# A change to a kernel

A Trainium2 kernel in raw Bass. Each change is traced through the code before it is run; then its result is given, and at the end why.

## The inputs

From the reference program:

~~~python
D_MODEL = 1024
BATCH = 1
SEQ = 1024
DEPTH = 2
ML_HEADS = 4
ML_DK = 64
ML_DV = 128
ML_CHUNK = 64
CONV_K = 4
GLA_HEADS = 4
GLA_DK = 64
GLA_DV = 128
GLA_CHUNK = 64
GLA_LOWRANK = 16
GLA_TAU = 16.0
ML_QK_W = ML_HEADS * ML_DK
ML_V_W = ML_HEADS * ML_DV
GLA_QK_W = GLA_HEADS * GLA_DK
GLA_V_W = GLA_HEADS * GLA_DV
AB_SPLITS = (2 * ML_QK_W, ML_V_W, ML_V_W, ML_HEADS, ML_HEADS, GLA_QK_W, GLA_QK_W, GLA_V_W, GLA_V_W, GLA_LOWRANK)
AB_IN = sum(AB_SPLITS)
AB_OUT = ML_V_W + GLA_V_W
SWA_Q_HEADS = 16
SWA_KV_HEADS = 2
SWA_HEAD_DIM = 64
SWA_GROUP = SWA_Q_HEADS // SWA_KV_HEADS
WINDOW = 128
ROT_DIM = SWA_HEAD_DIM // 4
ROPE_THETA = 500000.0
QKV_W = (SWA_Q_HEADS + 2 * SWA_KV_HEADS) * SWA_HEAD_DIM
N_GROUPS = 4
EXPERTS_PER_GROUP = 8
N_EXPERTS = N_GROUPS * EXPERTS_PER_GROUP
TOP_K = 2
D_FF_EXPERT = 512
MOE_BLOCK = 128
EPS = 1e-6
kernel_name = "hybrid_mlstm_gla_swa_hmoe"
F32 = jnp.float32
~~~

The reference program's inputs, by name, type and shape:

~~~text
x: float32 [1, 1024, 1024]
positions: int32 [1, 1024]
mix_norm: float32 [2, 1024]
ffn_norm: float32 [2, 1024]
final_norm: float32 [1024]
ab_w_in: float32 [1, 1024, 3096]
ab_conv_w: float32 [1, 4, 512]
ab_conv_b: float32 [1, 512]
ml_igate_b: float32 [1, 4]
ml_fgate_b: float32 [1, 4]
ml_head_norm: float32 [1, 512]
gla_w_lr_up: float32 [1, 16, 256]
gla_gate_b: float32 [1, 256]
gla_head_norm: float32 [1, 512]
ab_w_out: float32 [1, 1024, 1024]
swa_w_qkv: float32 [1, 1024, 1280]
swa_b_qkv: float32 [1, 1280]
swa_sinks: float32 [1, 16]
swa_w_o: float32 [1, 1024, 1024]
swa_b_o: float32 [1, 1024]
router_group_w: float32 [2, 1024, 4]
router_group_b: float32 [2, 4]
router_expert_w: float32 [2, 1024, 32]
router_expert_b: float32 [2, 32]
expert_w_gate: float32 [2, 32, 1024, 512]
expert_w_up: float32 [2, 32, 1024, 512]
expert_w_down: float32 [2, 32, 512, 1024]
~~~

## The kernel

This version passes the check below. Parts that the changes do not touch are left out, as marked.

~~~python
from contextlib import ExitStack
import concourse.bass as bass
from concourse import mybir
F32 = mybir.dt.float32
F32R = mybir.dt.float32r
I32 = mybir.dt.int32
U32 = mybir.dt.uint32
ALU = mybir.AluOpType
ACT = mybir.ActivationFunctionType
AX = mybir.AxisListType
ds = bass.ds
P = 128
BANK = 512
EPS = 1e-6
NEG = -1e30
ML_HEADS, GLA_HEADS, DK, DV = 4, 4, 64, 128
# ... lines 17 to 20 left out
Q_HEADS, KV_HEADS, HEAD_DIM, WINDOW = 16, 2, 64, 128
ROT = HEAD_DIM // 4
ROPE_THETA = 500000.0
N_GROUPS, PER_GROUP, TOP_K = 4, 8, 2
N_EXPERTS = N_GROUPS * PER_GROUP
# ... lines 26 to 52 left out
LEVELS = 1024 // P
TABLE = LEVELS * N_EXPERTS
# ... lines 55 to 60 left out
        self.late, self.levels = mem.sb("late", [P, 2, 8]), mem.sb("levels", [1, 1], I32)
# ... lines 62 to 67 left out
        self.both = x[:, 768:1024].rearrange("p (t e) -> p t e", t=8)
# ... lines 69 to 97 left out
        last = v.memset(logits[:, 0, 4:36], 0.0)
    else:
        last = v.tensor_tensor(logits[:, t, 4:36], logits[:, t - 1, 4:36], R.both[:, t - 1], ALU.add)
    return last
def rank_tokens(mm, c, R, logits, t, ranks):
    mm(ranks, c["tri_strict"][:], R.both[:, t], start=True, stop=False)
    return mm(ranks, c["ones"][:], logits[:, t, 4:36], start=False, stop=True)
def take_ranks(v, R, t, ranks):
    return v.tensor_tensor(R.work, R.hot[:, t % 2], bc(ranks, 1, 2), ALU.mult)
# ... lines 107 to 121 left out
        last = v.tensor_scalar(R.slot_hot[:, k], c["iota"][:], R.slot[:, k:k + 1], None, ALU.is_equal)
    return last
def enter_tokens(mm, R, entered):
    for k in range(2):
        last = mm(entered, R.slot_hot[:, k], R.block_hot[:, k].rearrange("p l n -> p (l n)"), start=(k == 0), stop=(k == 1))
    return last
def take_entries(v, R, t, entered):
    if t == 0:
        return v.tensor_copy(R.made, entered)
    return v.tensor_tensor(R.made, R.made, entered, ALU.add)
# ... lines 132 to 148 left out
def split_tensor(mem, name, shape):
# ... lines 150 to 165 left out
def experts(nc, keeper, c, A, layer, R, logits, weight, u_rows, y_rows, raw, raw_ready, over, after, ahead):
    E, UNITS, RAW, SPLIT = N_EXPERTS, 12, len(raw), 4
# ... lines 168 to 183 left out
        (last_hi, last_lo), hot = split_tensor(mem, "last", [P, 1024]), mem.sb("hot", [P, 8, P], F32R)
# ... lines 185 to 188 left out
        late, w_last, token, tokens, w_slot = mem.sb("late", [P, 2, 8]), mem.sb("w_last", [P, 8]), mem.sb("token", [P, 1]), mem.sb("tokens", [P, 8]), mem.sb("w_slot", [P, 1])
# ... lines 190 to 270 left out
                    last = nc.tensor.transpose(x_turned[:, k], x_rows[j][:, k * P:(k + 1) * P], c["ident"][:])
# ... lines 272 to 300 left out
                    last = nc.tensor.transpose(hid_turned[:, k], hid[:, k * P:(k + 1) * P], c["ident"][:])
# ... lines 302 to 313 left out
                    last = nc.tensor.transpose(x_turned[:, k], x_rows[0][:, k * P:(k + 1) * P], c["ident"][:])
# ... lines 315 to 448 left out
                v.tensor_tensor(last_parts[:].rearrange("p (t n) -> p t n", t=8), bc(c["ident"][:], 1, 8), bc(w_last[:], 2, P), ALU.mult)\
# ... lines 450 to 512 left out
def experts_over(nc, keeper, c, A, layer, R, u_rows, y_rows):
# ... lines 514 to 517 left out
    with ExitStack() as ctx:
# ... lines 519 to 530 left out
        def each_block(engine, body, first=None, last=None):
            count = engine.value_load(R.levels[0:1, 0:1], min_val=0, max_val=LEVELS - 1)
# ... lines 533 to 573 left out
                    last = nc.tensor.transpose(x_turned[:, k], x_rows[:, k * P:(k + 1) * P], c["ident"][:])
# ... lines 575 to 583 left out
                    last = nc.tensor.transpose(hid_turned[:, k], hid[:, k * P:(k + 1) * P], c["ident"][:])
# ... lines 585 to 614 left out
def load_first_units(sp, A, layer, raw, raw_ready, slots=range(6)):
    for m, (name, e) in enumerate((("expert_w_gate", 0), ("expert_w_up", 0), ("expert_w_gate", 1))):
        src = A[name][layer, e].rearrange("(p a k) n -> a p k n", p=P, a=2)
        for half in range(2):
# ... lines 619 to 700 left out
        part = c["swa_add"][:, slot]
# ... lines 702 to 712 left out
def layer0(nc, c, A, h, row_loads, const_loads, logits, router, gate_rows, u_rows, R, raw_ring, ring_ready, ahead):
    T, SLOTS, RAW, UNITS = 8, 3, 3, 9
    with ExitStack() as ctx:
# ... lines 716 to 737 left out
        slots = mem.sb("slots", [P, SLOTS, 1024])
        scratch = mem.sb("scratch", [P, 1024])
        s_odd = [mem.sb(f"s_odd{j}", [P, 2, DV]) for j in range(2)]
        o_hi, o_lo = split_tensor(mem, "o", [P, 8, P])
        gain_row, r_cols = mem.sb("gain_row", [P, 1024]), mem.sb("r_cols", [P, 8, P])
# ... lines 743 to 754 left out
        chunks = lambda x: x.rearrange("p (k n) -> p k n", n=P)
# ... lines 756 to 767 left out
        root, scale, square = mem.sb("root", [P, T]), mem.sb("scale", [P, T]), mem.sb("square", [P, DV])
        pairs = [mem.ps(f"pair{j}", [P, 1024]) for j in range(4)]
        bank = lambda n: pairs[n // 2][:, (n % 2) * BANK:(n % 2 + 1) * BANK]
# ... lines 771 to 779 stand in the diff
                 "u_hi_made", "u_lo_made", "small_made", "small_copied", "unit_hi_made", "unit_lo_made", "unit_done", "made", "taken", "gated",
# ... lines 781 to 783 left out
                 "scores_even", "scored", "prob_made", "prob_turned", "prob_copied", "att_masked", "k_end_made", "k_turned", "k_rows_made", "k_end_copied",
# ... lines 785 to 791 stand in the diff
        w_in = A["ab_w_in"][0].rearrange("(k p) n -> k p n", p=P)
# ... lines 793 to 801 left out
        with nc.Block() as block:
            @block.sync
            def _(sp):
                for dst, src in row_loads:
                    sp.dma_start(dst, src).then_inc(s["rows_ready"], 16)
# ... lines 807 to 868 left out
            def _(pool):
# ... lines 870 to 885 left out
                g.tensor_tensor(shifted[:].rearrange("p t h s -> p (t h) s"), bc(c["ident"][:], 1, 32),
                                bc(r[:].rearrange("p t h -> p (t h)"), 2, P), ALU.mult).then_inc(s["diag_made"], 1)
                pool.wait_ge(s["z_logged"], 1)
                pool.wait_ge(s["z_min"], 4)
                g.tensor_tensor(alpha_flat, alpha_flat, z_log, ALU.subtract).then_inc(s["la_made"], 1)
# ... lines 891 to 911 left out
                g.tensor_tensor(router[:], router[:], bc(c["ffn_gain0"], 2, 36), ALU.mult).then_inc(s["router_scaled"], 1)
                for t in range(3, T):
                    end_keys(t)
                pool.wait_ge(s["o_made"], 2 * T)
# ... lines 916 to 921 stand in the diff
                pool.wait_ge(stored[2], 32)
# ... lines 923 to 925 left out
            def _(pe):
                mm = nc.tensor.matmul
                pe.wait_ge(s["filled"], 1)
                def turn_x(t):
# ... lines 930 to 932 left out
                    for k in range(8):
                        last = nc.tensor.transpose(x_turned[t % 2][:, k], rows[t % 2][:, k * P:(k + 1) * P], c["ident"][:])
                    last.then_inc(s["turned_u"], 1)
                def small_product(half):
                    out = bank((2, 4)[half])[0:40]
# ... lines 938 to 978 left out
                        last = nc.tensor.transpose(bank(5)[:, 8 * t:8 * t + 8], if_cols[:, span(t)], c["ident"][32:40, 32:40])
# ... lines 980 to 1033 left out
                        nc.tensor.transpose(C_[:, a * P:(a + 1) * P], qk[:, 2 + a, span(t)], c["ident"][:])
                    for a in range(2):
                        last = nc.tensor.transpose(C_[:, 256 + a * P:256 + (a + 1) * P], k_end[t % 2][:, a], c["ident"][:])
                    last.then_inc(s["k_turned"], 1)
                def turn_prob(t):
                    pe.wait_ge(s["prob_made"], t + 1)
                    for head in range(4):
                        last = nc.tensor.transpose(AB[:, head * P:(head + 1) * P], prob[:, head * P:(head + 1) * P], c["ident"][:])
                    last.then_inc(s["prob_turned"], 1)
                def states(t, low):
# ... lines 1044 to 1069 left out
                def ml_intra(t):
                    pe.wait_ge(s["prob_copied"], t + 1)
                    for head in range(4):
                        last = mm(AB[:, head * DV:(head + 1) * DV], prob_t[:, head * P:(head + 1) * P], value(t, 0, head * DV, (head + 1) * DV), start=True, stop=True)
                    last.then_inc(s["ml_made"], 1)
                def gla(t, half):
                    if half == 0:
                        pe.wait_ge(s["s_odd_made"], t + 1)
                        pe.wait_ge(s["att_masked"], t + 1)
                        for head in range(4):
                            mm(G24[:, head * DV:(head + 1) * DV], att[:, head * P:(head + 1) * P], value(t, 1, head * DV, (head + 1) * DV),
# ... lines 1081 to 1084 left out
                    for chunk, from_state in ((0, s_even[t % 2]), (1, s_odd[t % 2])):
                        for a in range(2):
                            head = 2 * a + half
                            last = mm(G24[GLA_CHUNK * chunk:GLA_CHUNK * (chunk + 1), head * DV:(head + 1) * DV],
                                      gqk[part, a, P * t + GLA_CHUNK * chunk:P * t + GLA_CHUNK * (chunk + 1)], from_state[part, a],
                                      start=False, stop=(chunk == 1 and head == 3), skip_group_check=True)
                    last.then_inc(s[("gla_even", "gla_made")[half]], 1)
                def turn_out(u, half):
# ... lines 1093 to 1130 stand in the diff
                        pe.wait_ge(s["router_scaled"], 1)
# ... lines 1132 to 1219 stand in the diff
                    if t + 1 < T:
                        scores(t + 1, 0)
                    between(t, 6)
# ... lines 1223 to 1228 stand in the diff
                for t in range(1, 4):
                    turn_x(t)
                small_product(0)
                pe.wait_ge(s["by_channel_made"], 1)
                for g in range(22):
# ... lines 1234 to 1261 left out
                        sum_alpha(2 * (g - 6))
                        sum_alpha(2 * (g - 6) + 1)
# ... lines 1264 to 1271 stand in the diff
                for t in range(T):
                    act.dma_start(h[:, t], x_tiles[t]).then_inc(x_ready[t], 16)
                act.wait_ge(s["filled"], 1)
                def x_root(t):
# ... lines 1276 to 1278 left out
                    a.activation(root[:, t:t + 1], c["sums"][:, t:t + 1], ACT.Sqrt, bias=c["eps"][:], scale=1.0 / 1024).then_inc(s["rooted"], 1)
                def u_high(t):
                    act.wait_ge(s["turned_u"], t + 1)
                    a.activation(u_hi[:, t], x_turned[t % 2], ACT.Copy).then_inc(s["u_hi_made"], 1)
                def unit_high(i):
# ... lines 1284 to 1291 left out
                    a.activation(unit_hi[:, place(i)], raw[i % RAW][:], ACT.Copy, scale=c["mix_gain0"][:, i % 8:i % 8 + 1]).then_inc(s["unit_hi_made"], 1)
# ... lines 1293 to 1392 left out
                def copy_prob(t):
                    act.wait_ge(s["prob_turned"], t + 1)
                    if t >= 1:
                        act.wait_ge(s["ml_made"], t)
                    a.activation(prob_t[:], AB, ACT.Copy).then_inc(s["prob_copied"], 1)
# ... lines 1398 to 1400 left out
                def scale_ml(t):
                    act.wait_ge(s["comb_made"], t + 1)
                    for head in range(4):
                        x = value(t, 0, head * DV, (head + 1) * DV)
                        last = a.activation(x, x, ACT.Copy, scale=inv[:, t, head:head + 1], accum_out=mean[:, t, head:head + 1])
                    last.then_inc(s["ml_scaled"], 1)
                    act.drain()
                def copy_gla(t):
                    act.wait_ge(s["gla_made"], t + 1)
                    a.activation(value(t, 1, 0, BANK), G24, ACT.Copy).then_inc(s["gla_copied"], 1)
                    act.drain()
                def squares(t):
# ... lines 1413 to 1420 left out
                    a.activation(rstd[:, t], spread[:, t], ACT.Sqrt, bias=c["eps"][:], scale=1.0 / DV).then_inc(s["spread_done"], 1)
                def scale_outputs(t):
                    act.wait_ge(s["rstd_made"], t + 1)
                    for mixer in range(2):
                        for head in range(4):
                            x, factor = value(t, mixer, head * DV, (head + 1) * DV), rstd[:, t, 4 * mixer + head:4 * mixer + head + 1]
                            if mixer == 0:
                                last = a.activation(x, x, ACT.Identity, scale=factor, bias=shift[:, t, head:head + 1])
                            else:
                                last = a.activation(x, x, ACT.Copy, scale=factor)
# ... lines 1431 to 1439 stand in the diff
                    act.drain()
                    a.activation(root[:, u:u + 1], c["sums"][:, u:u + 1], ACT.Sqrt, bias=c["eps"][:], scale=1.0 / 1024).then_inc(s["h_rooted"], 1)
                def router_cols(u, half):
# ... lines 1443 to 1478 stand in the diff
                    a.activation(ahead.w_hi[u][:], raw_ring[u][:], ACT.Copy).then_inc(ahead.hi_ready, 1)
            @block.vector
            def _(dve):
                v = nc.vector
                flat = lambda x: x[:].rearrange("p t h -> p (t h)")
                def rows_of(t):
                    dve.wait_ge(s["rooted"], t + 1)
                    v.reciprocal(scale[:, t:t + 1], root[:, t:t + 1])
# ... lines 1487 to 1489 left out
                    v.tensor_scalar(rows[t % 2], h[:, t], scale[:, t:t + 1], None, ALU.mult).then_inc(s["rows_made"], 1)
                def u_low(t):
                    dve.wait_ge(s["u_hi_made"], t + 1)
                    v.tensor_tensor(u_lo[:, t], x_turned[t % 2], u_hi[:, t].bitcast(F32), ALU.subtract).then_inc(s["u_lo_made"], 1)
                def unit_low(i):
                    dve.wait_ge(s["unit_hi_made"], i + 1)
                    v.scalar_tensor_tensor(unit_lo[:, place(i)], raw[i % RAW][:], c["mix_gain0"][:, i % 8:i % 8 + 1], unit_hi[:, place(i)].bitcast(F32),
                                           ALU.mult, ALU.subtract).then_inc(s["unit_lo_made"], 1)
                def take(n):
                    slab, j = n // 8, n % 8
                    dve.wait_ge(s["made"], n + 1)
                    if slab < 2:
                        half, m = j // 4, j % 4
                        dst = qk[:, m, 3 + half * BANK:3 + (half + 1) * BANK] if slab == 0 else gqk[:, m, half * BANK:(half + 1) * BANK]
                    else:
                        dst = value(j, slab - 4, 0, BANK)
# ... lines 1506 to 1666 left out
                def gla_states(t):
# ... lines 1668 to 1676 left out
                def combine_ml(t):
# ... lines 1678 to 1693 left out
                    v.reciprocal(inv[:, t], den[:, t]).then_inc(s["comb_made"], 1)
                def shifts(t):
                    dve.wait_ge(s["ml_scaled"], t + 1)
                    v.tensor_scalar(shift[:, t], mean[:, t], -1.0 / DV, None, ALU.mult).then_inc(s["shifts_made"], 1)
                def factors(t):
                    dve.wait_ge(s["spread_done"], t + 1)
                    v.reciprocal(rstd[:, t], rstd[:, t])
                    dve.drain()
                    v.tensor_tensor(shift[:, t], shift[:, t], rstd[:, t, 0:4], ALU.mult).then_inc(s["rstd_made"], 1)
                def w_low(k):
                    dve.wait_ge(s["w_hi_made"], k + 1)
                    v.scalar_tensor_tensor(w_lo[:, k], w_raw[:, k], c["y_gain"][:, k:k + 1], w_hi[:, k].bitcast(F32), ALU.mult, ALU.subtract).then_inc(s["w_lo_made"], 1)
# ... lines 1706 to 1724 stand in the diff
                        dve.wait_ge(s["gain_ready"], 16)
# ... lines 1726 to 1810 stand in the diff
    n_qk, n_heads = n_q + n_kv, Q_HEADS + KV_HEADS
    GROUPS, PER, T = 4, 4, 8
# ... lines 1813 to 1815 left out
    with ExitStack() as ctx:
        ahead.place(nc, 1, keeper)
        with ExitStack() as under:
            first = Memory(nc, under, "l1o", keeper)
            first.sb("before", [P, 5 * 2048])
            o_hi, o_lo = split_tensor(first, "o", [P, 8, P])
# ... lines 1822 to 1826 left out
        squares, bias_o = raw_ring[4][:, 0:1024], raw_ring[4][:, 1024:2048]
# ... lines 1828 to 1832 left out
        with ExitStack() as under:
            late = Memory(nc, under, "l1k", keeper).sb("late", [P, 3, 1024])
# ... lines 1835 to 1848 left out
        root, scale, neg_sinks = mem.sb("root", [P, T]), mem.sb("scale", [P, T]), mem.sb("neg_sinks", [P, Q_HEADS])
# ... lines 1850 to 1852 left out
        chunks = lambda x: x.rearrange("p (k n) -> p k n", k=8)
# ... lines 1854 to 1859 left out
        r_cols = chunks(bias_o)
# ... lines 1861 to 1864 left out
        scores, out, product, Q_ = wide[0][:, 0:2 * BANK], wide[0][:, 2 * BANK:], wide[1][:, 0:2 * BANK], wide[1][:, 2 * BANK:]
        four = lambda x: x.rearrange("p (k n) -> p k n", k=4)
        logit_out, ranks, entered = Q_[:, 0:36], Q_[:, 64:64 + N_EXPERTS], Q_[:, 128:128 + TABLE]
        last_logits = turned[:, 0, 0:36]
        last_ranks, before_last, last_entered, counted = scores[:, 0:N_EXPERTS], scores[:, 64:64 + TABLE], scores[:, BANK:BANK + TABLE], out[:, 0:N_EXPERTS]
# ... lines 1870 to 2025 left out
                    last = nc.tensor.transpose(turned[:, k], h[:, t, k * P:(k + 1) * P], c["ident"][:])
# ... lines 2027 to 2069 left out
                    last = nc.tensor.transpose(turned[:, k], q[:, 0, k * P:(k + 1) * P], c["ident"][:])
# ... lines 2071 to 2075 left out
                nc.tensor.transpose(dst, q[:, t, n_q:n_qk], c["ident"][:]).then_inc(s["k_turned"], 1)
# ... lines 2077 to 2104 left out
                        last = nc.tensor.transpose(turned[:, 2 * i + b if n else i], p_of[:, i, b], c["ident"][:])
# ... lines 2106 to 2138 left out
                    last = nc.tensor.transpose(Q_[:, (k % 4) * P:(k % 4 + 1) * P], q[:, u, k * P:(k + 1) * P], c["ident"][:])
# ... lines 2140 to 2163 left out
                    last = nc.tensor.transpose(Q_[:, (k % 4) * P:(k % 4 + 1) * P], h[:, u, k * P:(k + 1) * P], c["ident"][:])
                last.then_inc(s["r_turned"], 1)
            def route_product(u, part=range(8)):
                if u == 0:
                    pe.wait_ge(s["router_scaled"], 1)
                for k in part:
                    if k % 4 == 0:
                        pe.wait_ge(s["r_cols_made"], 2 * u + (2 if u + 1 < T else k // 4 + 1))
                    last = nc.tensor.matmul(logit_out if u + 1 < T else last_logits, r_cols[:, k], router[:, k], start=(k == 0), stop=(k == 7))
                if k == 7:
                    last.then_inc(s["r_made"], 1)
            def rank(t, dst):
                pe.wait_ge(s["chosen"], t + 1)
                rank_tokens(nc.tensor.matmul, c, R, logits, t, dst).then_inc(s["ranked"], 1)
            def enter(t, dst):
                pe.wait_ge(s["marked"], t + 1)
                enter_tokens(nc.tensor.matmul, R, dst).then_inc(s["entered"], 1)
            def count():
                nc.tensor.matmul(counted, c["ones"][:], R.both[:, T - 1], start=True, stop=False)
                nc.tensor.matmul(counted, c["ones"][:], logits[:, T - 1, 4:36], start=False, stop=True).then_inc(s["counted"], 1)
# ... lines 2184 to 2296 left out
            def out_high(u, half):
                act.wait_ge(s["o_turned"], 2 * u + half + 1)
                if half == 0 and u >= 1:
                    act.wait_ge(s["o_made"], 2 * u)
                a.activation(o_hi[:, 4 * half:4 * half + 4], four(Q_), ACT.Copy).then_inc(s["o_hi_made"], 1)
            def h_root(u):
                act.wait_ge(s["h_made"], 2 * u + 2)
                a.activation(r_rows[u], h[:, u], ACT.Square, accum_out=c["sums"][:, u:u + 1])
                act.drain()
                a.activation(root[:, u:u + 1], c["sums"][:, u:u + 1], ACT.Sqrt, bias=c["eps"][:], scale=1.0 / 1024).then_inc(s["h_rooted"], 1)
            def router_cols(u, half):
                act.wait_ge(s["r_turned"], 2 * u + half + 1)
                if u == 0 and half == 0:
                    act.wait_ge(s["h_biased"], T)
                elif half == 0:
                    act.wait_ge(s["r_made"], u)
                a.activation(r_cols[:, 4 * half:4 * half + 4], four(Q_), ACT.Copy).then_inc(s["r_cols_made"], 1)
# ... lines 2314 to 2376 left out
            def scale_of(t):
                dve.wait_ge(s["rooted"], t + 1)
                v.reciprocal(scale[:, t:t + 1], root[:, t:t + 1])
                dve.drain()
# ... lines 2381 to 2434 left out
            def out_low(u, half):
                part = slice(4 * half, 4 * half + 4)
                dve.wait_ge(s["o_hi_made"], 2 * u + half + 1)
                v.tensor_tensor(o_lo[:, part], four(Q_), o_hi[:, part].bitcast(F32), ALU.subtract).then_inc(s["o_lo_made"], 1)
            def residual(u, b):
                part = slice(b * BANK, (b + 1) * BANK)
                dve.wait_ge(s["o_made"], 2 * u + b + 1)
                dve.wait_ge(s["h_biased"], u + 1)
                v.tensor_tensor(h[:, u, part], h[:, u, part], product[:, part], ALU.add).then_inc(s["h_made"], 1)
# ... lines 2444 to 2447 left out
            def normed_rows(u):
                if u == 0:
                    dve.wait_ge(s["gain_ready"], 16)
                by_chunk = lambda x: x.rearrange("p (q k) -> p k q", k=8)
                v.scalar_tensor_tensor(chunks(r_rows[u]), by_chunk(h[:, u]), scale[:, u:u + 1], by_chunk(row_a[:, 0:1024]), ALU.mult, ALU.mult)\
                    .then_inc(s["r_rows_made"], 1)
# ... lines 2454 to 2459 left out
                last = v.scalar_tensor_tensor(logits[:, u], logit_out if u + 1 < T else last_logits, scale[:, u:u + 1], c["router_b"][:, 1], ALU.mult, ALU.add)
# ... lines 2461 to 2467 left out
            def place_late(t):
                dve.wait_ge(s["ranked"], t + 1)
                if t < T - 1:
                    dve.wait_ge(s["entered"], t)
                take_ranks(v, R, t, last_ranks)
                if t < T - 1:
                    take_entries(v, R, t - 1, before_last)
                dve.drain()
                mark_places(v, dve, c, R, t).then_inc(s["marked"], 1)
            def take_late_entries(t):
                dve.wait_ge(s["entered"], t + 1)
                take_entries(v, R, t, last_entered)
                dve.drain()
# ... lines 2481 to 2540 left out
    S.sync, S.gpsimd, S.tensor, S.scalar, S.vector, S.sync_early, S.scalar_early, S.vector_early = sync, gpsimd, tensor, scalar, vector, sync_early, scalar_early, vector_early
    S.until_first_tile = until_first_tile
def finish(nc, keeper, before, c, A, h, weight, y_rows, out, S):
    T, ACC, both = 8, 4, (2, 4, 6)
# ... lines 2545 to 2548 left out
        scale, root = mem.sb("scale", [P, T]), mem.sb("root", [P, T])
# ... lines 2550 to 2631 left out
    S.sync, S.gpsimd, S.tensor, S.scalar, S.vector, S.sync_early, S.scalar_early, S.vector_early = sync, gpsimd, tensor, scalar, vector, sync_early, scalar_early, vector_early
# ... lines 2633 to 2639 left out
        logits, router, weight = mem.sb("logits", [P, 8, 36]), mem.sb("router", [P, 8, 36]), mem.sb("weight", [P, 2, 8])
        R = Routing(mem)
# ... lines 2642 to 2676 left out
~~~

## The check

Each version is built for the chip and then run in the instruction-level simulator with its race detector on. The run must end, and the outputs must be finite and agree with the reference within bounds. A version can fail by a data race, a semaphore race, a deadlock, NaN or inf, wrong values, a read of memory that it has not written, or a refusal by the build. The simulator fills memory that was never written with NaN and refuses most reads of bytes that still belong to an earlier tile.

## Change 1, to the kernel above

~~~diff
--- before.py
+++ after.py
@@ -771,9 +771,11 @@
         x_turned = [chunks(pairs[2 + j][:]) for j in range(2)]
         AB, C_, G24, G13 = (bank(n) for n in (4, 5, 6, 7))
         P_, Q_ = bank(2), bank(3)
-        ranks, entered = Q_[:, 64:64 + N_EXPERTS], Q_[:, 128:128 + TABLE]
-        last_ranks, before_last, last_entered, counted = AB[:, 0:N_EXPERTS], AB[:, 64:64 + TABLE], C_[:, 0:TABLE], G13[:, 0:N_EXPERTS]
-        last_logits = bank(0)[:, 0:36]
+        ranks, entered, counted = Q_[:, 64:64 + N_EXPERTS], Q_[:, 128:128 + TABLE], Q_[:, 448:448 + N_EXPERTS]
+        MIXED = T - 2
+        out_bank = lambda u, half: Q_ if u < MIXED else (AB, C_)[half]
+        sum_bank = lambda u, b: P_ if u < MIXED or (u, b) == (MIXED, 1) else G13 if (u, b) == (T - 1, 0) else G24
+        row_bank = lambda u, half: Q_ if (u, half) < (MIXED - 1, 1) else bank(1 - half)
         inter_of = lambda t: pairs[1 if t == 0 else 0][:, 0:720].rearrange("p (h n) -> p h n", h=4)
         U_of = lambda t: pairs[1 if t == 0 else 0][:, 700:700 + 2 * (DV + 1)].rearrange("p (a n) -> p a n", a=2)
         names = ("rows_ready", "consts_ready", "filled", "by_channel_turned", "by_channel_made", "small_ready", "small_split", "rooted", "rows_made", "turned_u",
@@ -785,7 +787,7 @@
                  "states_even", "states_made", "s_odd_made", "s_even_made", "ml_made", "comb_made", "state_made", "gla_even", "gla_made", "gla_copied",
                  "ml_scaled", "shifts_made", "spread_done", "rstd_made", "rows_scaled", "rows_gated", "w_hi_made", "w_lo_made", "gain_ready", "router_ready",
                  "o_turned", "o_hi_made", "o_lo_made", "o_made", "h_made", "h_rooted", "r_rows_made", "r_turned", "r_cols_made", "r_done",
-                 "router_scaled", "logits_made", "chosen", "ranked", "marked", "entered", "counted", "tabled")
+                 "router_scaled", "last_scaled", "last_unit_rows", "logits_made", "chosen", "ranked", "marked", "entered", "counted", "tabled")
         s = {n: mem.sem(n) for n in names}
         x_ready, raw_ready, w_ready, gates_ready, x_back, stored, gates_kept = ([mem.sem(f"{n}{j}") for j in range(k)] for n, k in (
             ("x_ready", T), ("raw_ready", RAW), ("w_ready", T), ("gates_ready", SLOTS), ("x_back", SLOTS), ("stored", SLOTS), ("gates_kept", 2)))
@@ -916,6 +918,9 @@
                 g.memset(ahead.x_rows[0][:], 0.0)
                 pool.wait_ge(stored[0], 48)
                 g.memset(ahead.x_rows[1][:], 0.0)
+                pool.wait_ge(s["last_unit_rows"], 1)
+                rows_b = chunks(slots[:, (T - 1) % SLOTS])
+                g.tensor_tensor(rows_b, rows_b, gain_row[:].rearrange("p (q k) -> p k q", k=8), ALU.mult).then_inc(s["r_rows_made"], 1)
                 pool.drain()
                 pool.wait_ge(s["tabled"], 1)
                 pool.wait_ge(stored[1], 48)
@@ -1093,38 +1098,53 @@
                     if half == 0:
                         pe.wait_ge(s["rows_gated"], u + 1)
                         pe.wait_ge(s["taken"], taken_after(N))
+                    if u == MIXED:
+                        pe.wait_ge(s["comb_made"], T)
+                        pe.wait_ge(s["k_end_copied"], T)
+                    elif u > MIXED:
+                        pe.wait_ge(s["o_lo_made"], 2 * u - 1 + half)
+                    elif half == 0:
                         if u >= 1:
                             pe.wait_ge(s["o_lo_made"], 2 * u)
-                        if u >= 1:
                             pe.wait_ge(s["r_cols_made"], 2 * u - 1)
                     else:
                         pe.wait_ge(s["o_lo_made"], 2 * u + 1)
                     for k in range(4 * half, 4 * half + 4):
-                        last = nc.tensor.transpose(Q_[:, (k % 4) * P:(k % 4 + 1) * P], h[:, u, k * P:(k + 1) * P], c["ident"][:])
+                        last = nc.tensor.transpose(out_bank(u, half)[:, (k % 4) * P:(k % 4 + 1) * P], h[:, u, k * P:(k + 1) * P], c["ident"][:])
                     last.then_inc(s["o_turned"], 1)
                 def project_out(u, b, first, end):
                     for k in range(first, end):
                         if k % 4 == 0 and b == 0:
                             pe.wait_ge(s["o_lo_made"], 2 * u + k // 4 + 1)
-                        if k == 0 and 2 * u + b >= 1:
+                        if k == 0 and (u, b) == (MIXED, 0):
+                            pe.wait_ge(s["gla_copied"], T)
+                        elif k == 0 and (u, b) == (MIXED, 1):
+                            pe.wait_ge(s["h_made"], 2 * MIXED)
+                        elif k == 0 and (u, b) == (T - 1, 0):
+                            pe.wait_ge(s["s_even_made"], T)
+                        elif k == 0 and (u, b) == (T - 1, 1):
+                            pe.wait_ge(s["h_made"], 2 * MIXED + 1)
+                        elif k == 0 and 2 * u + b >= 1:
                             pe.wait_ge(s["h_made"], 2 * u + b)
                         if u == 0 and b == 0:
                             pe.wait_ge(s["w_lo_made"], k + 1)
                         for n, (x, w) in enumerate(((o_hi, w_hi), (o_hi, w_lo), (o_lo, w_hi))):
-                            last = mm(P_, x[:, k], w[:, k, b * BANK:(b + 1) * BANK], start=(k == 0 and n == 0), stop=(k == 7 and n == 2))
+                            last = mm(sum_bank(u, b), x[:, k], w[:, k, b * BANK:(b + 1) * BANK], start=(k == 0 and n == 0), stop=(k == 7 and n == 2))
                         if k == 7:
                             last.then_inc(s["o_made"], 1)
                 def turn_rows(u, half):
                     pe.wait_ge(s["h_made"], 2 * u + half + 1)
-                    if half == 0:
+                    if (u, half) in ((MIXED - 1, 1), (MIXED, 0)):
+                        pe.wait_ge(s["comb_made"], T)
+                    elif (u, half) > (MIXED, 0):
+                        pe.wait_ge(s["r_cols_made"], 2 * u + half - 1)
+                    elif half == 0:
                         if u >= 1:
                             pe.wait_ge(s["logits_made"], u)
-                    elif u + 1 < T:
+                    else:
                         pe.wait_ge(s["o_lo_made"], 2 * u + 4)
-                    else:
-                        pe.wait_ge(s["r_cols_made"], 2 * u + 1)
                     for k in range(4 * half, 4 * half + 4):
-                        last = nc.tensor.transpose(Q_[:, (k % 4) * P:(k % 4 + 1) * P], h[:, u, k * P:(k + 1) * P], c["ident"][:])
+                        last = nc.tensor.transpose(row_bank(u, half)[:, (k % 4) * P:(k % 4 + 1) * P], h[:, u, k * P:(k + 1) * P], c["ident"][:])
                     last.then_inc(s["r_turned"], 1)
                 def route_product(u, part=range(8)):
                     if u == 0:
@@ -1132,88 +1152,65 @@
                     for k in part:
                         if k % 4 == 0:
                             pe.wait_ge(s["r_cols_made"], 2 * u + (2 if u + 1 < T else k // 4 + 1))
-                        last = mm(Q_[:, 0:36] if u + 1 < T else last_logits, r_cols[:, k], router[:, k], start=(k == 0), stop=(k == 7))
+                        if k == 0 and u >= MIXED:
+                            pe.wait_ge(s["logits_made"], u)
+                        last = mm(Q_[:, 0:36], r_cols[:, k], router[:, k], start=(k == 0), stop=(k == 7))
                     if k == 7:
                         last.then_inc(s["r_done"], 1)
-                def rank(t, dst):
+                def rank(t):
                     pe.wait_ge(s["chosen"], t + 1)
-                    rank_tokens(mm, c, R, logits, t, dst).then_inc(s["ranked"], 1)
-                def enter(t, dst):
+                    rank_tokens(mm, c, R, logits, t, ranks).then_inc(s["ranked"], 1)
+                def enter(t):
                     pe.wait_ge(s["marked"], t + 1)
-                    enter_tokens(mm, R, dst).then_inc(s["entered"], 1)
+                    enter_tokens(mm, R, entered).then_inc(s["entered"], 1)
                 def count():
                     mm(counted, c["ones"][:], R.both[:, T - 1], start=True, stop=False)
                     mm(counted, c["ones"][:], logits[:, T - 1, 4:36], start=False, stop=True).then_inc(s["counted"], 1)
                 def between(t, part):
                     u = t - 2
-                    here, late = 0 <= u < T, 0 <= u - 1 < T
                     if t < 2:
                         group_part(22 + t, part)
                     elif part == 0:
-                        if t == T + 2:
-                            pe.wait_ge(s["comb_made"], T)
-                            rank(T - 2, last_ranks)
-                            enter(T - 3, before_last)
-                        if late:
+                        if u >= 1:
                             project_out(u - 1, 1, 5, 7)
                     elif part == 1:
-                        if late:
+                        if u >= 1:
                             project_out(u - 1, 1, 7, 8)
-                        if here:
-                            turn_out(u, 0)
-                        if t == T + 2:
-                            route_product(T - 1, range(4))
+                        turn_out(u, 0)
                     elif part == 2:
-                        if here:
-                            turn_out(u, 1)
+                        turn_out(u, 1)
                     elif part == 3:
-                        if here:
-                            project_out(u, 0, 0, 2)
-                        if late:
+                        project_out(u, 0, 0, 2)
+                        if u >= 1:
                             turn_rows(u - 1, 1)
-                        if here:
-                            project_out(u, 0, 2, 4)
-                        if late:
-                            route_product(u - 1, range(8) if u < T else range(4, 8))
-                        if 1 <= u - 1 < T - 1:
-                            rank(u - 2, ranks)
-                        if 2 <= u - 1 < T - 1:
-                            enter(u - 3, entered)
+                        project_out(u, 0, 2, 4)
+                        if u >= 1:
+                            route_product(u - 1)
+                        if u >= 2:
+                            rank(u - 2)
+                        if u >= 3:
+                            enter(u - 3)
                     elif part == 4:
-                        if here:
-                            project_out(u, 0, 4, 8)
+                        project_out(u, 0, 4, 8)
                     elif part == 5:
-                        if here:
-                            project_out(u, 1, 0, 2)
-                        if t == T + 2:
-                            enter(T - 2, last_entered)
-                            rank(T - 1, last_ranks)
-                            count()
-                            enter(T - 1, last_entered)
+                        project_out(u, 1, 0, 2)
                     elif part == 6:
-                        if here:
-                            project_out(u, 1, 2, 4)
-                            turn_rows(u, 0)
-                    elif here:
+                        project_out(u, 1, 2, 4)
+                        turn_rows(u, 0)
+                    else:
                         project_out(u, 1, 4, 5)
                 def mix(t):
-                    if t < T:
-                        turn_prob(t)
+                    turn_prob(t)
                     between(t, 0)
-                    if t < T:
-                        states(t, 0)
+                    states(t, 0)
                     between(t, 1)
-                    if t < T:
-                        states(t, 1)
+                    states(t, 1)
                     between(t, 2)
-                    if t < T:
-                        ml_intra(t)
+                    ml_intra(t)
                     between(t, 3)
-                    if t < T:
-                        gla(t, 0)
+                    gla(t, 0)
                     between(t, 4)
-                    if t < T:
-                        gla(t, 1)
+                    gla(t, 1)
                     if t + 1 < T:
                         turn_keys(t + 1)
                     between(t, 5)
@@ -1223,6 +1220,40 @@
                     if t + 1 < T:
                         scores(t + 1, 1)
                     between(t, 7)
+                def after_mixing():
+                    a, b = T - 2, T - 1
+                    turn_out(a, 0)
+                    turn_out(a, 1)
+                    project_out(a - 1, 1, 5, 8)
+                    project_out(a, 0, 0, 4)
+                    turn_rows(a - 1, 1)
+                    project_out(a, 0, 4, 8)
+                    route_product(a - 1)
+                    rank(a - 2)
+                    enter(a - 3)
+                    project_out(a, 1, 0, 4)
+                    turn_rows(a, 0)
+                    turn_out(b, 0)
+                    turn_out(b, 1)
+                    project_out(a, 1, 4, 8)
+                    project_out(b, 0, 0, 4)
+                    turn_rows(a, 1)
+                    rank(a - 1)
+                    enter(a - 2)
+                    project_out(b, 0, 4, 8)
+                    route_product(a)
+                    project_out(b, 1, 0, 4)
+                    turn_rows(b, 0)
+                    enter(a - 1)
+                    project_out(b, 1, 4, 8)
+                    rank(a)
+                    route_product(b, range(4))
+                    turn_rows(b, 1)
+                    route_product(b, range(4, 8))
+                    enter(a)
+                    rank(b)
+                    count()
+                    enter(b)
                 turn_x(0)
                 pe.wait_ge(s["rows_ready"], 16 * len(row_loads))
                 nc.tensor.transpose(bank(0)[:, 0:60], c["channel_rows"][:], c["ident"][0:60, 0:60]).then_inc(s["by_channel_turned"], 1)
@@ -1264,8 +1295,9 @@
                     if 5 <= g < 9:
                         spread_r(2 * (g - 5))
                         spread_r(2 * (g - 5) + 1)
-                for t in range(T + 3):
+                for t in range(T):
                     mix(t)
+                after_mixing()
             @block.scalar
             def _(act):
                 a = nc.scalar
@@ -1431,9 +1463,9 @@
                     last.then_inc(s["rows_scaled"], 1)
                 def out_high(u, half):
                     act.wait_ge(s["o_turned"], 2 * u + half + 1)
-                    if half == 0 and u >= 1:
+                    if half == (u >= MIXED) and u >= 1:
                         act.wait_ge(s["o_made"], 2 * u)
-                    a.activation(o_hi[:, 4 * half:4 * half + 4], chunks(Q_), ACT.Copy).then_inc(s["o_hi_made"], 1)
+                    a.activation(o_hi[:, 4 * half:4 * half + 4], chunks(out_bank(u, half)), ACT.Copy).then_inc(s["o_hi_made"], 1)
                 def h_root(u):
                     act.wait_ge(s["h_made"], 2 * u + 2)
                     a.activation(slots[:, u % SLOTS], h[:, u], ACT.Square, accum_out=c["sums"][:, u:u + 1])
@@ -1443,36 +1475,51 @@
                     act.wait_ge(s["r_turned"], 2 * u + half + 1)
                     if half == 0 and u >= 1:
                         act.wait_ge(s["r_done"], u)
-                    a.activation(r_cols[:, 4 * half:4 * half + 4], chunks(Q_), ACT.Copy).then_inc(s["r_cols_made"], 1)
+                    a.activation(r_cols[:, 4 * half:4 * half + 4], chunks(row_bank(u, half)), ACT.Copy).then_inc(s["r_cols_made"], 1)
+                def scale_last_rows():
+                    u = T - 1
+                    act.wait_ge(s["last_scaled"], 1)
+                    a.activation(chunks(slots[:, u % SLOTS]), h[:, u].rearrange("p (q k) -> p k q", k=8), ACT.Copy, scale=scale[:, u:u + 1])\
+                        .then_inc(s["last_unit_rows"], 1)
                 copy_k_end(0)
-                for t in range(T + 3):
-                    u, v = t - 2, t - 3
-                    if t < T:
-                        copy_prob(t)
-                    if 0 <= u < T:
+                for t in range(T):
+                    u, w = t - 2, t - 3
+                    copy_prob(t)
+                    if u >= 0:
                         out_high(u, 0)
                         out_high(u, 1)
-                    if 0 <= v < T:
-                        h_root(v)
-                        router_cols(v, 1)
+                    if w >= 0:
+                        h_root(w)
+                        router_cols(w, 1)
                     if t < 2:
                         w_high(2 * t)
                         w_high(2 * t + 1)
-                    if t < T:
-                        scale_ml(t)
+                    scale_ml(t)
                     if t == 2:
                         for k in range(4, 8):
                             w_high(k)
-                    if 1 <= t <= T:
+                    if t >= 1:
                         scale_outputs(t - 1)
-                    if t < T:
-                        copy_gla(t)
+                    copy_gla(t)
                     if t + 1 < T:
                         copy_k_end(t + 1)
-                    if t < T:
-                        squares(t)
-                    if 0 <= u < T:
+                    squares(t)
+                    if u >= 0:
                         router_cols(u, 0)
+                out_high(T - 2, 0)
+                out_high(T - 2, 1)
+                scale_outputs(T - 1)
+                h_root(T - 3)
+                router_cols(T - 3, 1)
+                router_cols(T - 2, 0)
+                out_high(T - 1, 0)
+                out_high(T - 1, 1)
+                h_root(T - 2)
+                router_cols(T - 2, 1)
+                router_cols(T - 1, 0)
+                h_root(T - 1)
+                router_cols(T - 1, 1)
+                scale_last_rows()
                 act.wait_ge(s["o_made"], 2 * T)
                 for u in range(2):
                     act.wait_ge(ring_ready[u], 16)
@@ -1706,19 +1753,21 @@
                 def out_low(u, half):
                     part = slice(4 * half, 4 * half + 4)
                     dve.wait_ge(s["o_hi_made"], 2 * u + half + 1)
-                    v.tensor_tensor(o_lo[:, part], chunks(Q_), o_hi[:, part].bitcast(F32), ALU.subtract).then_inc(s["o_lo_made"], 1)
+                    v.tensor_tensor(o_lo[:, part], chunks(out_bank(u, half)), o_hi[:, part].bitcast(F32), ALU.subtract).then_inc(s["o_lo_made"], 1)
                 def residual(u, b):
                     dve.wait_ge(s["o_made"], 2 * u + b + 1)
                     dve.wait_ge(x_back[u % SLOTS], 16 * (u // SLOTS + 1))
                     part = slice(b * BANK, (b + 1) * BANK)
-                    v.tensor_tensor(h[:, u, part], P_, slots[:, u % SLOTS, part], ALU.add).then_inc(s["h_made"], 1)
+                    v.tensor_tensor(h[:, u, part], sum_bank(u, b), slots[:, u % SLOTS, part], ALU.add).then_inc(s["h_made"], 1)
                 def gate_rows_of(t):
                     dve.wait_ge(s["rows_scaled"], t + 1)
                     dve.wait_ge(gates_ready[t % SLOTS], 16 * (t // SLOTS + 1))
                     v.tensor_tensor(h[:, t], h[:, t], slots[:, t % SLOTS], ALU.mult).then_inc(s["rows_gated"], 1)
                 def scale_of(u):
                     dve.wait_ge(s["h_rooted"], u + 1)
-                    v.reciprocal(scale[:, u:u + 1], root[:, u:u + 1])
+                    last = v.reciprocal(scale[:, u:u + 1], root[:, u:u + 1])
+                    if u == T - 1:
+                        last.then_inc(s["last_scaled"], 1)
                     dve.drain()
                 def normed_rows(u):
                     if u == 0:
@@ -1726,85 +1775,104 @@
                     by_chunk = lambda x: x.rearrange("p (q k) -> p k q", k=8)
                     v.scalar_tensor_tensor(chunks(slots[:, u % SLOTS]), by_chunk(h[:, u]), scale[:, u:u + 1], by_chunk(gain_row[:]), ALU.mult, ALU.mult)\
                         .then_inc(s["r_rows_made"], 1)
-                def take_logits(u):
+                def take_logits(u, t_ranked, t_entered):
                     dve.wait_ge(s["r_done"], u + 1)
-                    if 1 <= u < T - 1:
-                        dve.wait_ge(s["ranked"], u)
-                    if 2 <= u < T - 1:
-                        dve.wait_ge(s["entered"], u - 1)
-                    last = v.scalar_tensor_tensor(logits[:, u], Q_[:, 0:36] if u + 1 < T else last_logits, scale[:, u:u + 1], c["router_b"][:, 0], ALU.mult, ALU.add)
-                    if 1 <= u < T - 1:
-                        last = take_ranks(v, R, u - 1, ranks)
-                    if 2 <= u < T - 1:
-                        last = take_entries(v, R, u - 2, entered)
+                    last = v.scalar_tensor_tensor(logits[:, u], Q_[:, 0:36], scale[:, u:u + 1], c["router_b"][:, 0], ALU.mult, ALU.add)
+                    if t_ranked >= 0:
+                        dve.wait_ge(s["ranked"], t_ranked + 1)
+                        if t_entered >= 0:
+                            dve.wait_ge(s["entered"], t_entered + 1)
+                        last = take_ranks(v, R, t_ranked, ranks)
+                    if t_entered >= 0:
+                        last = take_entries(v, R, t_entered, entered)
                     last.then_inc(s["logits_made"], 1)
                     dve.drain()
                     choose_experts(v, dve, c, R, logits, u).then_inc(s["chosen"], 1)
-                def place_late(t):
+                def mark(t):
+                    mark_places(v, dve, c, R, t).then_inc(s["marked"], 1)
+                def entries_of(t):
+                    dve.wait_ge(s["entered"], t + 1)
+                    take_entries(v, R, t, entered)
+                def ranks_of(t):
                     dve.wait_ge(s["ranked"], t + 1)
-                    if t < T - 1:
-                        dve.wait_ge(s["entered"], t)
-                    take_ranks(v, R, t, last_ranks)
-                    if t < T - 1:
-                        take_entries(v, R, t - 1, before_last)
-                    dve.drain()
-                    mark_places(v, dve, c, R, t).then_inc(s["marked"], 1)
-                def take_late_entries(t):
-                    dve.wait_ge(s["entered"], t + 1)
-                    take_entries(v, R, t, last_entered)
+                    take_ranks(v, R, t, ranks)
                     dve.drain()
                 weighted_keys(0)
                 probabilities(0)
                 mask_att(0)
-                for t in range(T + 3):
+                for t in range(T):
                     u, w = t - 2, t - 3
                     if t < 3:
                         take(42 + 2 * t)
                         take(43 + 2 * t)
-                    if t == T + 2:
-                        place_late(T - 2)
-                    if 0 <= w < T:
+                    if w >= 0:
                         residual(w, 1)
-                    if 0 <= u < T:
+                    if u >= 0:
                         out_low(u, 0)
-                    if t < T:
-                        gla_states(t)
-                    if 0 <= u < T:
+                    gla_states(t)
+                    if u >= 0:
                         out_low(u, 1)
-                    if 1 <= t <= T:
+                    if t >= 1:
                         factors(t - 1)
                     if t < 2:
                         w_low(2 * t)
                         w_low(2 * t + 1)
-                    if t < T:
-                        combine_ml(t)
+                    combine_ml(t)
                     if t == 2:
                         for k in range(4, 8):
                             w_low(k)
-                    if 0 <= w < T:
+                    if w >= 0:
                         scale_of(w)
                         normed_rows(w)
-                        take_logits(w)
-                    if 0 <= u < T:
+                        take_logits(w, w - 1, w - 2)
+                    if u >= 0:
                         residual(u, 0)
-                    if 2 <= t <= T:
+                    if t >= 2:
                         gate_rows_of(t - 1)
-                    if t < T:
-                        shifts(t)
+                    shifts(t)
                     if t + 1 < T:
                         weighted_keys(t + 1)
-                    if 1 <= w < T - 1:
-                        mark_places(v, dve, c, R, w - 1).then_inc(s["marked"], 1)
+                    if w >= 1:
+                        mark(w - 1)
                     if t + 1 < T:
                         probabilities(t + 1)
                         mask_att(t + 1)
                     if t == 1:
                         gate_rows_of(0)
-                take_late_entries(T - 2)
-                place_late(T - 1)
+                a, b = T - 2, T - 1
+                factors(b)
+                out_low(a, 0)
+                residual(a - 1, 1)
+                out_low(a, 1)
+                scale_of(a - 1)
+                normed_rows(a - 1)
+                residual(a, 0)
+                gate_rows_of(b)
+                take_logits(a - 1, a - 2, a - 3)
+                out_low(b, 0)
+                mark(a - 2)
+                residual(a, 1)
+                out_low(b, 1)
+                scale_of(a)
+                normed_rows(a)
+                entries_of(a - 2)
+                ranks_of(a - 1)
+                mark(a - 1)
+                residual(b, 0)
+                take_logits(a, -1, -1)
+                residual(b, 1)
+                entries_of(a - 1)
+                ranks_of(a)
+                mark(a)
+                scale_of(b)
+                take_logits(b, -1, -1)
+                entries_of(a)
+                ranks_of(b)
+                mark(b)
                 dve.wait_ge(s["counted"], 1)
                 take_levels(v, dve, c, R, counted)
-                take_late_entries(T - 1)
+                entries_of(b)
+                dve.drain()
                 make_tables(v, dve, R).then_inc(s["tabled"], 1)
 def layer1(nc, keeper, before, c, A, h, weight, y_rows, logits, router, u_rows, R, raw_ring, ring_ready, S, ahead):
     n_q, n_kv, half = Q_HEADS * HEAD_DIM, KV_HEADS * HEAD_DIM, ROT // 2
~~~

### Trace

1. Hunks in diff order.
- Bank names: `ranks`, `entered` and now `counted` (448:480) all lie in `Q_` (bank 3). `MIXED` = 6. `out_bank` is `Q_`, then AB/C_ (banks 4/5). `sum_bank` is `P_`, G24 or G13 (banks 2/6/7). `row_bank` is `Q_`, then bank 0/1.
- Semaphores `last_scaled` and `last_unit_rows` are added.
- Pool: multiplies slot 1 by `gain_row` and increments `r_rows_made`.
- PE: new waits in `turn_out`, `project_out`, `turn_rows` and `route_product`; `between` trimmed; `after_mixing` added.
- ACT: `out_high` wait condition, `scale_last_rows`, unrolled tail.
- DVE: `take_logits(u, t_ranked, t_entered)` reads logits before its waits on `ranked` and `entered`; unrolled tail.

2. `turn_out` banks. For u=6 it writes AB and C_ after `comb_made` 8 and `k_end_copied` 8. For u=7 it waits `o_lo_made` 13 for AB and 14 for C_. Those are `out_low(6,0)` and `out_low(6,1)`, each after its `out_high`. Closed.

3. Can `out_high(6,0)` overwrite `o_hi[0:4]` too early, now that only half 1 waits `o_made` 12? `project_out(5,1,0..5)` is issued before `turn_out(6,0)`, and the Trainium skill's TensorE page says MATMULs complete in program order. So `o_turned` 13 covers the k=0..3 reads. For u=7, `project_out(6,1,0,4)` precedes `turn_out(7,0)`. Half 1 waits `o_made` 14, which `project_out(a, 1, 4, 8)` supplies without needing it. Closed.

4. `sum_bank`: (5,1) is `P_`; (6,0) is G24 after `gla_copied` 8; (6,1) is `P_` after `h_made` 12, which is `residual(5,1)`; (7,0) is G13 after `s_even_made` 8; (7,1) is G24 after `h_made` 13, which is `residual(6,0)`. The increments of `s_even_made` are in left-out lines, so whether it reaches 8 is not shown.

5. `row_bank`: (5,0) is `Q_`, (5,1) bank 0, (6,0) bank 1, (6,1) bank 0, (7,0) bank 1, (7,1) bank 0. The first two uses of banks 0 and 1 wait `comb_made` 8. Then `2 * u + half - 1` gives 12, 13, 14, which are `router_cols(5,1)`, `(6,0)` and `(6,1)`, the previous readers of banks 0, 1, 0. Closed as far as printed.

6. Does the tail deadlock? `out_high(6,1)` needs `o_made` 12, from `project_out(a - 1, 1, 5, 8)`, which follows `turn_out(6,1)` and needs neither. `route_product(5)` needs `r_cols_made` 12, after `turn_rows(5,1)`. DVE `take_logits(5, 4, 3)` needs `r_done` 6, `ranked` 5 and `entered` 4; `enter(3)` needs `marked` 4, given by `mark(3)` at t=7. `turn_rows(6,0)` needs `h_made` 13. `route_product(6)` needs `r_cols_made` 14 and `logits_made` 6. `route_product(7)` needs `logits_made` 7, and `take_logits(a, -1, -1)` waits only `r_done` 7. `rank(7)` needs `chosen` 8, from `take_logits(b, -1, -1)`. No cycle in printed lines.

7. Last rows. `h_root(7)` squares into slot 1 after `h_made` 16, so `residual(7,1)` has read the slot. ACT then waits `last_scaled` and writes scaled rows. Pool waits `last_unit_rows` and multiplies in place; all its operands are SBUF, which Pool may access. `r_rows_made` is 7 from DVE before `last_scaled`, so Pool's increment is the eighth and ordered. `gain_row` was waited for by DVE earlier in that chain. `stored[1]` 48 is waited for after this product. Closed.

8. Routing values. `mark(4)` follows entries 0..3; `mark(5)` follows `entries_of(4)`; `mark(6)` follows `entries_of(5)`; `mark(7)` follows `entries_of(6)`. `rank(6)` waits `chosen` 7, after `ranks_of(5)`. `enter(5)` waits `marked` 6, after `entries_of(4)`. No byte is overwritten before its reader. The `count` group is consecutive on PE, so its `start` breaks no open sum in `Q_`.

9. Is bank 3 free of PE writes while DVE reads it? In the loop, PE runs `route_product(u - 1)`, `rank(u - 2)`, `enter(u - 3)` back to back. At t=7, u=5: `route_product(4)` increments `r_done` to 5, then `rank(3)` writes `Q_[:, 64:96]` once `chosen` is 4, which the previous trip gave, and `enter(2)` writes `Q_[:, 128:...]` once `marked` is 3, also given.
DVE `take_logits(4, 3, 2)` now does `dve.wait_ge(s["r_done"], u + 1)` and at once reads `Q_[:, 0:36]`. The waits for `ranked` 4 and `entered` 3 stand after that read. Before the change both stood in front of it. Nothing orders `rank(3)` or `enter(2)` against the logits read. The columns are disjoint, but the PSUM page says a TensorE write and a VectorE read in one bank × quadrant collide even at disjoint columns, across all four quadrants here. The first trip with it is t=4: w=1, with `rank(0)` behind `route_product(1)`.

10. Do other orderings hide this? `rank(u - 1)` waits `chosen` u only, reached by the previous `take_logits`; it does not wait `logits_made` of the current product. So the collision window opens directly after `r_done`.

11. The same question in the tail. `route_product(7)` is followed by `enter(6)`, whose `marked` 7 was given before `scale_of(b)`; DVE then reads `Q_[:, 0:36]` in `take_logits(b, -1, -1)`, unordered. `rank(b)` gives `ranked` 8 and PE immediately runs `count()` into `Q_[:, 448:480]` while `ranks_of(b)` may read `Q_[:, 64:96]`. `entries_of(4)` and `ranks_of(5)` read bank 3 while `route_product(6)`, waiting only `logits_made` 6 and `r_cols_made` 14, may write it. Previously `counted` was in G13 and the last results were spread over AB, C_ and bank 0.

12. Weighing. The byte-level ordering, counts and Pool path hold where printed; `s_even_made` stays unseen. The earliest fault is the unordered same-bank pair in step 9, repeated through the loop and in the tail. The forecast is a PSUM bank conflict between a TensorE write and a VectorE read. What keeps this uncertain is that the pairs touch disjoint columns, so a detector that compares bytes alone would not report them.

Verdict before the run: it fails with a data race (chance of passing: 35 in 100).

### Result

The version failed with a data race.

~~~text
PsumBankConflict: PSUM bank conflict (core 0): DVE READ(l0_pair1) and the earlier PE WRITE(l0_pair1) both use PSUM bank 3, partitions 0-31, and nothing orders them: the earlier instruction is PE instruction #1718 and engine DVE is only synchronized with PE instructions through #1716.
Prior Instruction I-2361 :  PE Matmult out=[dt.float32@l0_pair1_set+576:[[1024, 128], [1, 32]]] in=[dt.float32@base_logits_set+4:[[288, 128], [1, 32]], dt.float32@base_ones_set:[[128, 128], [1, 128]]] start_tensor_calc=False stop_tensor_calc=True tile_size=(128, 128) tile_position=(0, 0)  update:S[l0_ranked]++1
Current Instruction I-4549 : DVE TensorScalarPtr wait:S[l0_r_done]>=2 out=[dt.float32@base_logits_set+36:[[288, 128], [1, 36]]] in=[dt.float32@l0_pair1_set+512:[[1024, 128], [1, 36]], dt.float32@l0_scale_set+1:[[8, 128], [1, 1]], dt.float32@base_router_b_set:[[72, 128], [1, 36]]] op0=AluOpType.mult reverse0=False op1=AluOpType.add reverse1=False apply_transpose=False is_tensor_scalar_addr=False is_scalar_tensor_tensor=True is_tensor_tensor_scan=False negate_second_output=False 
~~~

## Trying a fix

Step 9 found this: I-2361, PE #1718, updates `l0_ranked` as the second matmul of `rank(0)`; I-4549, waiting `l0_r_done>=2`, is the logits read of `take_logits(1, 0, -1)`, both in bank 3. A repair must order this pair and the similar ones of step 11, or put the accesses of a pair in different banks.

~~~diff
--- before.py
+++ after.py
@@ -1154,5 +1154,5 @@
                             pe.wait_ge(s["r_cols_made"], 2 * u + (2 if u + 1 < T else k // 4 + 1))
                         if k == 0 and u >= MIXED:
-                            pe.wait_ge(s["logits_made"], u)
+                            pe.wait_ge(s["marked"], u)
                         last = mm(Q_[:, 0:36], r_cols[:, k], router[:, k], start=(k == 0), stop=(k == 7))
                     if k == 7:
@@ -1162,4 +1162,5 @@
                     rank_tokens(mm, c, R, logits, t, ranks).then_inc(s["ranked"], 1)
                 def enter(t):
+                    pe.wait_ge(s["chosen"], min(t + 2, T))
                     pe.wait_ge(s["marked"], t + 1)
                     enter_tokens(mm, R, entered).then_inc(s["entered"], 1)
@@ -1778,9 +1779,10 @@
                 def take_logits(u, t_ranked, t_entered):
                     dve.wait_ge(s["r_done"], u + 1)
+                    if t_ranked >= 0:
+                        dve.wait_ge(s["ranked"], t_ranked + 1)
+                    if t_entered >= 0:
+                        dve.wait_ge(s["entered"], t_entered + 1)
                     last = v.scalar_tensor_tensor(logits[:, u], Q_[:, 0:36], scale[:, u:u + 1], c["router_b"][:, 0], ALU.mult, ALU.add)
                     if t_ranked >= 0:
-                        dve.wait_ge(s["ranked"], t_ranked + 1)
-                        if t_entered >= 0:
-                            dve.wait_ge(s["entered"], t_entered + 1)
                         last = take_ranks(v, R, t_ranked, ranks)
                     if t_entered >= 0:
@@ -1792,4 +1794,5 @@
                     mark_places(v, dve, c, R, t).then_inc(s["marked"], 1)
                 def entries_of(t):
+                    dve.wait_ge(s["ranked"], min(t + 2, T))
                     dve.wait_ge(s["entered"], t + 1)
                     take_entries(v, R, t, entered)
@@ -1867,8 +1870,9 @@
                 scale_of(b)
                 take_logits(b, -1, -1)
+                dve.wait_ge(s["counted"], 1)
                 entries_of(a)
                 ranks_of(b)
                 mark(b)
-                dve.wait_ge(s["counted"], 1)
+                dve.wait_ge(s["entered"], T)
                 take_levels(v, dve, c, R, counted)
                 entries_of(b)
~~~

`take_logits` now reads after `rank` and `enter`. In the tail, `route_product` waits for `marked`, `enter` for `chosen`, and the DVE reads for `ranked`, `counted` and `entered`, so bank 3 changes hands in order. Each awaited increment precedes its wait's dependents, so no cycle appears. The remaining risk is a second fault behind this one: `s_even_made` reaching 8, or readers of banks 0 and 4 to 7 in left-out lines. A pass is more likely than not. Chance of passing: 77 in 100.

The patched version passed the check.

The run confirms the patch as a whole; it was not run on a chip, and no run tested the tail waits alone. It cures the fault with real ordering: the logits read follows `rank` and `enter`, and in the tail bank 3 passes between PE and DVE by semaphores. It gives up overlap: `route_product(6)` and `route_product(7)` now wait for `mark(5)` and `mark(6)`. The bank layout of the change stays.

## Why change 1 failed

The deciding rule, in the Trainium skill's PSUM page and in the message, is one bank × quadrant for two engines, disjoint columns included. Before the change the `ranked` and `entered` waits stood in front of the logits read, and the last results lay in other banks. By that page, accesses that overlap on a chip raise `PSUM_COLLISION` and can return wrong reads; this kernel on a chip is not run.

The trace in hindsight. The forecast before the first run was right, and step 9 decided it: its first trip, "t=4: w=1, with `rank(0)` behind `route_product(1)`", is exactly the reported pair.

The failure settles step 12's doubt: the checker reports disjoint columns of one bank. Step 4 left `s_even_made` open because its increments are left out; the patched version ran to its end with that wait in place, so the count does reach 8.

The tail pairs of step 11 follow from the printed order, but the failing run stopped before showing them. The patched version keeps these accesses in bank 3 and orders them by waits on `marked`, `chosen`, `ranked`, `counted` and `entered`.

To carry over. When a change moves a semaphore wait past a PSUM access, or moves results into a bank that is already in use, list the accesses that another engine may make to the same bank and 32-partition quadrants, disjoint columns included, and find the wait that orders each pair.
